# A change to a kernel

A Trainium2 kernel in raw Bass. Each change is traced through the code before it is run; then its result is given, and at the end why.

## The inputs

From the reference program:

~~~python
D_MODEL = 1024
BATCH = 1
SEQ = 256
DEPTH = 2
MEM_LEN = 256
EPS = 1e-6
RW_HEAD = 64
RW_HEADS = D_MODEL // RW_HEAD
RW_DECAY_LORA = 64
RW_AAA_LORA = 64
RW_MV_LORA = 32
RW_GN_EPS = 64e-5
GDN_HEAD = 128
GDN_HEADS = D_MODEL // GDN_HEAD
GDN_CONV = 4
GDN_CHUNK = 64
MLA_HEADS = 8
MLA_HEAD = D_MODEL // MLA_HEADS
MLA_Q_RANK = 256
MLA_KV_RANK = 256
IDX_HEADS = 8
IDX_HEAD = 64
TOPK_MAX = 256
Q_BLOCK = 128
XA_HEADS = 4
XA_HEAD = D_MODEL // XA_HEADS
D_FF = 2816
N_EXPERTS = 8
TOP_K = 2
D_FF_EXPERT = 3584
N_DENSE = (DEPTH + 1) // 2
N_MOE = DEPTH // 2
A_SPLITS = (D_MODEL, D_MODEL, D_MODEL, RW_DECAY_LORA, RW_AAA_LORA)
B_SPLITS = (3 * D_MODEL, GDN_HEADS, GDN_HEADS)
C_SPLITS = (MLA_Q_RANK, MLA_KV_RANK, IDX_HEAD, IDX_HEADS)
A_IN = sum(A_SPLITS)
B_IN = sum(B_SPLITS)
C_IN = sum(C_SPLITS)
G_IN = 3 * D_MODEL
D_IN = A_IN + B_IN + C_IN + G_IN
kernel_name = 'hybrid_rwkv7_gdn_dsa_moe_block'
~~~

The reference program's inputs, by name, type and shape:

~~~text
x: float32 [1, 256, 1024]
mem: float32 [1, 256, 1024]
norm_mix: float32 [2, 1024]
w_in: float32 [2, 1024, 9944]
rw_mu: float32 [2, 3200]
rw_w0: float32 [2, 1024]
rw_w2: float32 [2, 64, 1024]
rw_a0: float32 [2, 1024]
rw_a2: float32 [2, 64, 1024]
rw_k_k: float32 [2, 1024]
rw_k_a: float32 [2, 1024]
rw_r_k: float32 [2, 16, 64]
rw_gn_g: float32 [2, 1024]
rw_gn_b: float32 [2, 1024]
rw_v0: float32 [1, 1024]
rw_v1: float32 [1, 1024, 32]
rw_v2: float32 [1, 32, 1024]
gdn_conv: float32 [2, 4, 3072]
gdn_A_log: float32 [2, 8]
gdn_dt_bias: float32 [2, 8]
gdn_norm_g: float32 [2, 128]
mla_q_norm: float32 [2, 256]
mla_w_uq: float32 [2, 256, 1024]
mla_kv_norm: float32 [2, 256]
mla_w_uk: float32 [2, 256, 8, 128]
mla_w_uv: float32 [2, 256, 8, 128]
idx_w_q: float32 [2, 256, 512]
idx_k_g: float32 [2, 64]
idx_k_b: float32 [2, 64]
w_mix_out: float32 [2, 1024, 1024]
mem_norm: float32 [1024]
norm_xattn: float32 [2, 1024]
xa_w_q: float32 [2, 1024, 1024]
xa_w_kv: float32 [2, 1024, 2048]
xa_w_o: float32 [2, 1024, 1024]
norm_ffn: float32 [2, 1024]
ffn_w_gate: float32 [1, 1024, 2816]
ffn_w_up: float32 [1, 1024, 2816]
ffn_w_down: float32 [1, 2816, 1024]
moe_router: float32 [1, 1024, 8]
moe_w_gate: float32 [1, 8, 1024, 3584]
moe_w_up: float32 [1, 8, 1024, 3584]
moe_w_down: float32 [1, 8, 3584, 1024]
final_norm: float32 [1024]
~~~

## The kernel

This version passes the check below. Parts that the changes do not touch are left out, as marked.

~~~python
import math
from contextlib import ExitStack
import numpy as np
import concourse.bass as bass
from concourse import mybir
F32 = mybir.dt.float32
ALU = mybir.AluOpType
ACT = mybir.ActivationFunctionType
AX = mybir.AxisListType
P = 128
D = 1024
T = 256
LAYERS = 2
KT = D // P
TT = T // P
EPS = 1e-6
RW_N = 64
RW_CHUNKS = T // RW_N
RW_PAIRS = D // P
# ... lines 20 to 28 left out
DECAY = math.exp(-0.5)
SLOT = 2048
MIX_SLOTS = 4
TAPS = 260
# ... lines 33 to 47 left out
CONSTS = [("ident", 128), ("ones", 128), ("blk", 128), ("maskbd", 128), ("antibd", 128),
          ("maskGA", 128), ("maskGB", 128), ("gdnmask", 256), ("level", 64 * LEVELS), ("eye2", 64),
          ("fill", 512), ("cumask", 512), ("slot", T)]
CCOL, NCONST = {}, 0
# ... lines 52 to 54 left out
def make_consts():
# ... lines 56 to 60 left out
    c = {
        "ident": s == t, "ones": np.ones((P, P)), "blk": same, "maskbd": same, "antibd": ~same,
        "maskGA": np.where(t < 64, strict, incl), "maskGB": np.where(t < 64, incl, strict),
        "gdnmask": np.concatenate([np.where(s < t, -1.0, 0.0), np.where(s <= t, 1.0, 0.0)], 1),
# ... lines 65 to 71 left out
    k = np.arange(T)[None, :]
    c["fill"] = np.concatenate([np.where(k <= q + P * a, 0.0, FILL) for a in range(TT)], 1)
    return np.concatenate([np.asarray(c[n], np.float32).reshape(P, w) for n, w in CONSTS], 1)
# ... lines 75 to 84 stand in the diff
        "w_hi w_lo wb_used f_hi act_f gu_full silu act_t down_full rt_full rt_d rt_e "
        "mo_xT mo_tok mo_m mo_A mo_yb mo_g0 mo_xg mo_used mo_act mo_tr mo_ah mo_al "
        "mo_gat mo_GA mo_gtr mo_GT mo_y mo_sc mo_x").split()
# ... lines 88 to 92 left out
    def inc(self, name):
        self.sent[name] = self.sent.get(name, 0) + 1
        self.latest = name
        return self.sems[name], 1
    def last(self):
        return self.sems[self.latest], self._at(self.latest, self.sent[self.latest])
    def need(self, name, k=1, spare=0, view=None):
        n = self.seen[name, view] = self.seen.get((name, view), 0) + k
        return self._at(name, n - spare) if n > spare else None
# ... lines 102 to 112 left out
def build(nc, x, mem, consts, params, w_in, w2, a2, v1, v2, w_uq, w_uk, w_uv, w_qI, w_mix, xa_q, xa_kv, xa_o,
          ff_g, ff_u, ff_d, router, me_g, me_u, me_d, final_norm, v_first, out):
    ctx = ExitStack()
    with ctx:
        def sb(name, shape):
            return ctx.enter_context(nc.sbuf_tensor(name, shape, F32))
        S = {n: ctx.enter_context(nc.semaphore(n)) for n in SEMS}
        bank = [ctx.enter_context(nc.psum_tensor(f"bank{i}", [P, 512], F32)) for i in range(8)]
# ... lines 121 to 130 left out
        small = sb("small", [P, 80])
# ... lines 132 to 134 left out
        arena = sb("arena", [P, MIXF])
# ... lines 136 to 142 left out
        def area(*shape):
            nonlocal at
            v = view(arena, at, *shape)
            at += math.prod(shape)
            assert at <= MIXF
            return v
# ... lines 149 to 151 left out
        rkv = area(24, T)
        qkv = view(ring, MIX_SLOTS * SLOT, 27, TAPS)
        raw = qkv[:, 0:4]
        branch = rkv[:, 0:KT, :]
# ... lines 156 to 160 left out
        ZR, BKt, Vad, GA, GB, XT = (area(4, 4, P) for _ in range(6))
        vfirst = view(arena, vf_at, KT, T)
        Ym1 = area(4, P)
        def tw(i):
            return tmp[:, 2 * i:2 * i + 2, :]
# ... lines 166 to 172 left out
        gt = area(10, T)
        g8, b8, ab = rkv[:, 16], rkv[:, 17], rkv[:, 18:22]
        gbt = view(arena, 22 * T, TT, 16)
        ab_at = at
        at += 4 * T
# ... lines 178 to 185 stand in the diff
        gR, gV, gS = area(4, P), area(4, P), area(4, P)
        gB = area(2, TT, 4, 64)
        GD_INV = [(gVU[:, i], gW[:, 2 * i:2 * i + 2]) for i in range(2)]
        HALF = (slice(0, 64), slice(64, P))
# ... lines 190 to 195 stand in the diff
            nt = heads2(gNT, n)
            return (nt[0:64, :, 0:64], nt[64:P, :, 64:P]), heads2(gXT, n), *GD_INV[i]
# ... lines 198 to 238 left out
        def C(name, a=0, b=None):
            lo, w = CCOL[name]
            return cs[:, lo + a:lo + (w if b is None else b)]
        def pc(l, name, j=0):
            return par[:, l, PCOL[name] + j:PCOL[name] + j + 1]
        def b4(ap, n=4):
            return ap.unsqueeze(1).to_broadcast([ap.shape[0], n, ap.shape[1]])
        def bk(i, lo=0, w=512):
            return bank[i][:, lo:lo + w]
# ... lines 248 to 251 left out
        def beside(main, side, per=1, turns=None):
            n = 0
            for _ in main or ():
                for _ in range(per):
                    if side is not None and (turns is None or n < turns):
                        next(side, None)
                        n += 1
            if side is not None and turns is None:
                for _ in side:
                    pass
# ... lines 262 to 370 left out
        def _(sp):
# ... lines 372 to 440 left out
        def _(pe):
# ... lines 442 to 452 left out
            def chunk(slots):
                s, _ = pe_s.next(slots)
# ... lines 455 to 589 left out
            def front_rw(cp):
                for p in range(2):
                    j = 2 * cp + p
                    mm(bk(0, p * T, T), wl[0:64, j * P:(j + 1) * P], lora[0:64, :], start=True, stop=True)
                    m = mm(bk(1, p * T, T), wl[64:128, j * P:(j + 1) * P], lora[64:128, :], start=True, stop=True)
# ... lines 595 to 606 stand in the diff
                        mm(bk(0, q * P, P), BK[0:64, 4 * p + q, :], ZR[0:64, s, q, :], start=True, stop=True)
                        m = mm(bk(1, q * P, P), BK[64:128, 4 * p + q, :], ZR[64:128, s, q, :], start=True, stop=True)
                        if q == 3:
                            m.then_inc(S["rw_G"], 1)
                    if p:
                        pe.wait_ge(S["rw_tm"], c.need("rw_tm"))
                    for q in range(4):
                        m = tr(bk(6, q * P, P), BK[:, 4 * p + q, :])
                        if q == 3:
                            m.then_inc(S["rw_tr"], 1)
                    yield
                    pe.wait_ge(S["rw_vv"], c.need("rw_vv"))
                    pe.wait_ge(S["rw_tm"], c.need("rw_tm"))
                    for q in range(4):
                        m = tr(bk(6, q * P, P), VV[:, q, :])
                        if q == 3:
                            m.then_inc(S["rw_tr"], 1)
                    pe.wait_ge(S["rw_N"], c.need("rw_N"))
                pe.wait_ge(S["rw_tm"], c.need("rw_tm"))
# ... lines 626 to 680 left out
            def recur_rw(g):
                heads = [(i, h) for i in range(4) for h in range(2)]
# ... lines 683 to 725 left out
            def front_gd(heads, bufs):
                gt, kq, dec, (b_bc, b_ss, b_kk, b_tr) = bufs
                for h in heads:
                    sel = C("ident")[0:8, h:h + 1].to_broadcast([8, P])
                    mm(bk(b_bc, 0, T), sel, g8[0:8, :], start=True, stop=True)
                    mm(bk(b_bc, T, T), sel, b8[0:8, :], start=True, stop=True).then_inc(S["gd_bc"], 1)
                    pe.wait_ge(S["gd_sq"], c.need("gd_sq"))
                    mm(bk(b_ss), C("ones"), gt[:, 0:2, :], start=True, stop=True).then_inc(S["gd_ss"], 1)
                    yield
                    yield
                    pe.wait_ge(S["gd_fm"], c.need("gd_fm"))
                    for t in range(TT):
                        m = mm(bk(b_kk, 256 * t, 256), gt[:, 3, t * P:(t + 1) * P], kq[:, t], start=True, stop=True)
                        if t:
                            m.then_inc(S["gd_kk"], 1)
                    tr(bk(b_tr, 0, P), gt[:, 3, 0:P])
                    for t in range(TT):
                        m = tr(bk(b_tr, (1 + t) * P, P), qkv[:, 16 + h, t * P:(t + 1) * P])
                        if t:
                            m.then_inc(S["gd_tr"], 1)
                    yield
                    pe.wait_ge(S["gd_N"], c.need("gd_N"))
                    pe.wait_ge(S["gd_tm"], c.need("gd_tm"))
            def gdn(l):
                pe.wait_ge(S["gd_g"], c.need("gd_g"))
                pe.wait_ge(S["gd_ab"], c.need("gd_ab"))
                for t in range(TT):
                    release(tr(bk(4, 16 * t, 8), g8[0:8, t * P:(t + 1) * P]))
                    m = tr(bk(4, 16 * t + 8, 8), b8[0:8, t * P:(t + 1) * P])
                    if t:
                        m.then_inc(S["gd_gT"], 1)
                pe.wait_ge(S["rkv_ready"], c.need("rkv_ready"))
                second = front_gd(range(4, 8), GD_BUFS[0])
                beside(front_gd((0, 2), GD_BUFS[0]), front_gd((1, 3), GD_BUFS[1]))
                beside(invert([gd_set(i, i) for i in range(2)], [heads2(gNT, i) for i in range(2)]), second, 1)
                beside(invert([gd_set(i, 2 + i) for i in range(2)], [heads2(gNT, 2 + i) for i in range(2)]), recur_gd(0))
                beside(recur_gd(1), None)
                gate = gates_beside(side_slot, 4)
                for i in range(4):
                    pe.wait_ge(S["gt_sq"], c.need("gt_sq"))
                    mm(bk(2), C("ones"), gt[:, 0:2, :], start=True, stop=True).then_inc(S["gt_ss"], 1)
                    for _ in range(4):
# ... lines 768 to 773 stand in the diff
                        for i in range(4):
                            m = mm(bk(0, i * P, P), ke[:, 4 * g + i, P:T], gS[:, i, :], start=True, stop=True)
# ... lines 776 to 779 left out
                    for i in range(4):
                        m = mm(bk(1, i * P, P), gXT[:, 4 * g + i, t, :], gR[:, i, :], start=True, stop=True)
# ... lines 782 to 792 left out
                    for i in range(4):
                        o = bk(6, i * P, P)
                        if t:
                            mm(o, gS[:, i, :], qe[:, 4 * g + i, P:T], start=True, stop=False)
                        m = mm(o, gV[:, i, :], gAT[:, 4 * g + i, t, :], start=not t, stop=True)
# ... lines 798 to 1118 left out
            for l in range(LAYERS):
# ... lines 1120 to 1131 left out
                    ffn(FF // 256)
                else:
                    moe_route()
# ... lines 1135 to 1140 stand in the diff
                nc.gpsimd.tensor_tensor(act_parts[1][:, pair, :], sil[:, q % 4], act_parts[0][:, pair, :], ALU.subtract
                                        ).then_inc(S["mo_al"], 1)
        @block.scalar
        def _(act):
            c = Counter(S)
            sc = nc.scalar
            def norm(src, gain, l, dst, x_new=(0, 0)):
                sc.preload_act_table_set("sqrt_and_others")
                for t in range(TT):
# ... lines 1150 to 1152 left out
                    sc.activation(sqj, src[:, t, :], ACT.Square, accum_out=small[:, t:t + 1]).then_inc(*c.inc("norm_ss"))
                act.wait_ge(S["norm_ms"], c.need("norm_ms"))
                act.wait_ge(*c.last())
                sc.activation(small[:, 4:6], small[:, 2:4], ACT.Sqrt).then_inc(*c.inc("norm_sd"))
                if dst is None:
                    return
                for k in range(KT // 2):
# ... lines 1160 to 1162 left out
                    sc.activation(dst[:, k, :], bk(4 + k // 2, (k % 2) * 256, T), ACT.Copy, scale=pc(l, gain, k)).then_inc(*c.inc("feat_ready"))
# ... lines 1164 to 1205 left out
            def side_gates(dst, units):
                for j in range(KT):
                    for _ in range(units - 1):
# ... lines 1209 to 1211 left out
            def gdn_beside():
                for n in range(24):
                    for _ in range(3):
                        yield
                    side_evac(qkv[:, n + 1, 3:3 + T], bk(7, 0, T))
                    yield
                for _ in range(7):
                    yield
                side_evac(qkv[0:8, 25:27, 3:3 + T], bk(7)[0:8].rearrange("p (a b) -> p a b", a=2))
# ... lines 1221 to 1226 left out
            def front_rw(l, cp):
                def values(p):
                    j = 2 * cp + p
                    act.wait_ge(*c.last())
                    sc.activation(VV[0:64, :, 64:128], rkv[0:64, 16 + j, :].rearrange("p (a b) -> p a b", a=4), ACT.Copy).then_inc(*c.inc("act_step"))
# ... lines 1232 to 1237 stand in the diff
                    sc.activation(tmp[:, 0 + p, :], bk(0, p * T, T), ACT.Sigmoid, bias=pc(l, "w0", 2 * cp + p)).then_inc(*c.inc("act_step"))
                    act.wait_ge(*c.last())
                    sc.activation(tmp[:, 6 + p, :], bk(1, p * T, T), ACT.Sigmoid, bias=pc(l, "a0", 2 * cp + p)).then_inc(*c.inc("rw_sig" if p else "act_step"))
                sc.preload_act_table_set("natural_log_exp_and_others")
# ... lines 1242 to 1253 stand in the diff
                sc.activation(tw(1), tw(1), ACT.Exp, scale=DECAY).then_inc(*c.inc("rw_exp"))
                if cp < RW_PAIRS // 2 - 1:
# ... lines 1256 to 1258 left out
                for p in range(2):
                    s = (2 * cp + p) % 4
                    act.wait_ge(S["rw_tr"], c.need("rw_tr"))
                    act.wait_ge(*c.last())
                    sc.activation(BKt[:, s], bk4(6), ACT.Copy).then_inc(*c.inc("rw_tm"))
                    yield
                    act.wait_ge(S["rw_tr"], c.need("rw_tr"))
                    act.wait_ge(*c.last())
                    sc.activation(Vad[:, s], bk4(6), ACT.Copy).then_inc(*c.inc("rw_tm"))
                    if p == 0:
                        values(1)
            def recur_rw(g):
                for q in range(RW_CHUNKS):
                    yield
                    act.wait_ge(S["rc_P2"], c.need("rc_P2"))
# ... lines 1274 to 1276 left out
            def rwkv(l):
# ... lines 1278 to 1284 left out
                if l == 0:
                    sc.dma_start(v_first.rearrange("p (a b) -> p a b", a=KT), rkv[:, 16:24, :]).then_inc(S["mem_dma"], 16)
# ... lines 1287 to 1325 left out
                for i in range(4):
# ... lines 1327 to 1329 left out
                    sc.activation(o, o, ACT.Ln).then_inc(*c.inc("act_step"))
                    act.wait_ge(*c.last())
                    sc.activation(o, o, ACT.Exp, scale=-0.5).then_inc(*c.inc("gn_sd"))
# ... lines 1333 to 1338 left out
            def silu(l, n):
                act.wait_ge(S["raw_free"], 49 * l + 25 + 4 * n + 4)
                act.wait_ge(*c.last())
                sc.activation(qkv[:, 4 * n:4 * n + 4, 0:T], qkv[:, 4 * n:4 * n + 4, 0:T], ACT.Silu).then_inc(*c.inc("rkv_ready" if n == 5 else "act_step"))
            def decays(l):
                a_raw, b_raw = qkv[0:8, 25, 3:3 + T], qkv[0:8, 26, 3:3 + T]
# ... lines 1345 to 1347 left out
                sc.activation(ab[0:8, 0, :], a_raw, ACT.Abs, bias=pc(l, "dt_bias")[0:8]).then_inc(*c.inc("act_step"))
                act.wait_ge(*c.last())
                sc.activation(ab[0:8, 3, :], a_raw, ACT.Relu, bias=pc(l, "dt_bias")[0:8]).then_inc(*c.inc("act_step"))
                act.wait_ge(*c.last())
                sc.activation(small[0:8, 8:9], pc(l, "A_log")[0:8], ACT.Exp).then_inc(*c.inc("act_step"))
                act.wait_ge(*c.last())
                sc.activation(ab[0:8, 1, :], ab[0:8, 0, :], ACT.Exp, scale=-1.0).then_inc(*c.inc("act_step"))
                act.wait_ge(*c.last())
# ... lines 1356 to 1370 stand in the diff
                    act.wait_ge(*c.last())
                    sc.activation(small[:, 32 + h:33 + h], small[:, 24 + h:25 + h], ACT.Exp).then_inc(*c.inc("act_step"))
                    act.wait_ge(*c.last())
                    sc.activation(dec, dec, ACT.Exp).then_inc(*c.inc("gd_dec"))
                    yield
                    yield
                    act.wait_ge(S["gd_tr"], c.need("gd_tr"))
                    act.wait_ge(*c.last())
                    sc.activation(ktm[:, h, :], bk(b_tr, 0, P), ACT.Copy, scale=small[:, 32 + h:33 + h]).then_inc(*c.inc("act_step"))
                    act.wait_ge(*c.last())
                    sc.activation(vtm[:, h].rearrange("p a b -> p (a b)"), bk(b_tr, P, T), ACT.Copy).then_inc(*c.inc("gd_tm"))
                    yield
            def recur_gd(g):
                for t in range(TT):
# ... lines 1385 to 1388 left out
                    act.wait_ge(*c.last())
                    sc.activation(branch[:, 4 * g:4 * g + 4, t * P:(t + 1) * P], bk4(6), ACT.Copy).then_inc(*c.inc("gr_Of"))
# ... lines 1391 to 1398 stand in the diff
                gate = side_gates(gate_gd, 2)
                for i in range(4):
                    act.wait_ge(S["gt_ms"], c.need("gt_ms"))
                    act.wait_ge(*c.last())
                    sc.activation(gt[:, 4:6, :], gt[:, 2:4, :], ACT.Ln).then_inc(*c.inc("act_step"))
                    act.wait_ge(*c.last())
                    sc.activation(gt[:, 6:8, :], gt[:, 4:6, :], ACT.Exp, scale=-0.5).then_inc(*c.inc("gt_sd"))
                    for _ in range(4):
                        next(gate)
                gates(gate_gd)
            def attention(heads, kt, masked, side=None):
                for h in range(heads):
                    act.wait_ge(S["at_max"], c.need("at_max"))
                    for qt in range(TT):
                        src = Lm[:, h % 2, qt * T:(qt + 1) * T] if masked else bk(2 + h % 2, qt * T, T)
                        act.wait_ge(*c.last())
                        sc.activation(Pr[:, h % 2, qt * T:(qt + 1) * T], src, ACT.Exp, bias=amax[:, h % 2, qt:qt + 1], accum_out=asum[:, h % 2, qt:qt + 1]).then_inc(*c.inc("at_exp"))
# ... lines 1416 to 1597 left out
            sc.activation(small[0:1, 78:79], par[0:1, 0, 0:1], ACT.Copy).then_inc(*c.inc("act_step"))
# ... lines 1599 to 1601 left out
            for l in range(LAYERS):
# ... lines 1603 to 1615 left out
                if l == 0:
                    for _ in range(3):
# ... lines 1618 to 1622 left out
            norm(xt, None, 0, None)
        @block.vector
# ... lines 1625 to 1630 stand in the diff
                v.tensor_scalar(small[:, 2:4], small[:, 0:2], 1.0 / D, EPS, ALU.mult, ALU.add).then_inc(*c.inc("norm_ms"))
                dve.wait_ge(*c.last())
                dve.wait_ge(S["norm_sd"], c.need("norm_sd"))
                v.reciprocal(small[:, 6:8], small[:, 4:6]).then_inc(*c.inc("dve_step"))
                dve.wait_ge(*c.last())
                for t in range(TT):
                    if final:
                        if t == 0:
                            dve.wait_ge(S["par_dma"], 64)
                        v.scalar_tensor_tensor(yflat[:, t * D:(t + 1) * D], src[:, t, :], small[:, 6 + t:7 + t],
                                                 memf[:, 0:4, :].rearrange("p a b -> p (a b)"), ALU.mult, ALU.mult).then_inc(*c.inc("norm_xn"))
                        dve.wait_ge(*c.last())
                    else:
                        v.tensor_scalar(xn[:, t, :], src[:, t, :], small[:, 6 + t:7 + t], None, ALU.mult).then_inc(*c.inc("norm_xn"))
                        dve.wait_ge(*c.last())
                if not final:
                    c.skip("norm_T", 2)
                    for k in range(KT // 2, KT):
                        if k % 2 == 0:
                            dve.wait_ge(S["norm_T"], c.need("norm_T"))
                        v.tensor_scalar(dst[:, k, :], bk(4 + k // 2, (k % 2) * 256, T), pc(l, gain, k), None, ALU.mult).then_inc(*c.inc("feat_half"))
                        dve.wait_ge(*c.last())
            def pad_raw():
                v.memset(qkv[:, 0:25, 0:3], 0.0).then_inc(*c.inc("dve_step"))
                dve.wait_ge(*c.last())
            def convs(l):
                for n in range(24):
                    dst = qkv[:, n, 0:T]
                    dve.wait_ge(S["proj_evac"], c.need("proj_evac"))
                    v.tensor_scalar(dst, qkv[:, n + 1, 0:T], pc(l, "conv", n), None, ALU.mult).then_inc(*c.inc("dve_step"))
# ... lines 1661 to 1668 left out
            def gated(g, first, last):
                c.skip("proj_evac", KT)
                for i in range(2):
                    t = slice(4 * i, 4 * i + 4)
                    dve.wait_ge(S["gate_sig"], c.need("gate_sig"))
                    v.tensor_tensor(yacc[:, t, :] if first else branch[:, t, :], g[:, t, :], branch[:, t, :], ALU.mult).then_inc(*c.inc("dve_step"))
                    dve.wait_ge(*c.last())
                    if not first:
                        v.tensor_tensor(yacc[:, t, :], yacc[:, t, :], branch[:, t, :], ALU.add).then_inc(*c.inc("merged" if last and i else "dve_step"))
                        dve.wait_ge(*c.last())
            def inverted(sets, corners=False):
                q4 = lambda ap: ap.rearrange("p (a b) -> p a b", a=4)
                for b in range(LEVELS):
                    for i, (nt, xt_, vu, w) in enumerate(sets):
                        dve.wait_ge(S["inv_F"], c.need("inv_F"))
                        v.tensor_tensor(q4(w[:, b % 2, :]), q4(bk(2 + i, 0, T)), b4(C("level", 64 * b, 64 * b + 64)), ALU.mult).then_inc(*c.inc("inv_W"))
# ... lines 1685 to 1690 left out
                        v.tensor_copy(gB[0:64, i, 0], q4(bk(2 + i, 0, T)[0:64])).then_inc(*c.inc("inv_W"))
# ... lines 1692 to 1695 left out
                        v.tensor_copy(xt_[0:64, :, 64:P], q4(bk(2 + i, 0, T)[0:64])).then_inc(*c.inc("inv_W"))
# ... lines 1697 to 1699 left out
            def front_rw(l, cp):
                j = 2 * cp
                s = j % 4
# ... lines 1703 to 1712 stand in the diff
                    dve.wait_ge(*c.last())
                v.scalar_tensor_tensor(kx, bon, 1.0, k_, ALU.add, ALU.mult).then_inc(*c.inc("dve_step"))
                dve.wait_ge(*c.last())
                for p in range(2):
                    v.scalar_tensor_tensor(bon[:, p, :], r_[:, p, :], pc(l, "r_k", j + p), kx[:, p, :], ALU.mult, ALU.mult).then_inc(*c.inc("rw_bon" if p else "dve_step"))
                    dve.wait_ge(*c.last())
                yield
                v.tensor_tensor_scan(cum.rearrange("p a b -> p (a b)"), C("cumask"), sig.rearrange("p a b -> p (a b)"), 0.0, ALU.mult, ALU.add).then_inc(*c.inc("dve_step"))
                dve.wait_ge(*c.last())
# ... lines 1722 to 1729 stand in the diff
                dve.wait_ge(S["rw_sqrt"], c.need("rw_sqrt"))
                v.tensor_tensor(kk, kk, nrm, ALU.mult).then_inc(*c.inc("dve_step"))
                dve.wait_ge(*c.last())
                v.tensor_tensor(icl, kk, icl, ALU.mult).then_inc(*c.inc("dve_step"))
                dve.wait_ge(*c.last())
                dve.wait_ge(S["rw_exp"], c.need("rw_exp"))
                for lo in (0, 64):
                    p_ = slice(lo, lo + 64)
                    za, zb = slice(lo, lo + 64), slice(64 - lo, 128 - lo)
                    f = lambda ap: ap[p_].rearrange("p a (b c) -> p (a b) c", b=4)
                    zr = ZR[p_, s:s + 2].rearrange("p a b c -> p (a b) c")
                    v.tensor_tensor(BK[p_, :, za], f(icl), f(cum), ALU.mult).then_inc(*c.inc("dve_step"))
# ... lines 1742 to 1750 stand in the diff
                    dve.wait_ge(*c.last())
                yield
                for p in range(2):
                    dve.wait_ge(S["rw_G"], c.need("rw_G"))
                    v.tensor_tensor(GA[:, s + p], bk4(0), b4(C("maskGA")), ALU.mult).then_inc(*c.inc("dve_step"))
                    dve.wait_ge(*c.last())
                    v.tensor_tensor(GB[:, s + p], bk4(1), b4(C("maskGB")), ALU.mult).then_inc(*c.inc("rw_N"))
                    dve.wait_ge(*c.last())
                    yield
            def rwkv(l):
                pad_raw()
                for n in range(25):
                    dst = rkv[:, n, :] if n < 24 else lora
                    dve.wait_ge(S["proj_evac"], c.need("proj_evac"))
                    v.tensor_tensor(dst, raw[:, n % 4, 2:258], raw[:, n % 4, 3:259], ALU.subtract).then_inc(*c.inc("dve_step"))
                    dve.wait_ge(*c.last())
                    v.scalar_tensor_tensor(dst, dst, pc(l, "mu", n), raw[:, n % 4, 3:259], ALU.mult, ALU.add).then_inc(*c.inc("raw_free"))
                    dve.wait_ge(*c.last())
                for p_, o_ in (HALF, HALF[::-1]):
                    v.memset(XT[p_, :, :, o_], 0.0).then_inc(*c.inc("dve_step"))
                    dve.wait_ge(*c.last())
                if l:
                    dve.wait_ge(S["mem_dma"], 48)
                    for j in range(KT):
                        d = tmp[:, 2 + j % 2, :]
                        v.tensor_tensor(d, vfirst[:, j, :], rkv[:, 16 + j, :], ALU.subtract).then_inc(*c.inc("dve_step"))
                        dve.wait_ge(*c.last())
                        dve.wait_ge(S["vres_sig"], c.need("vres_sig"))
                        v.tensor_tensor(d, d, tmp[:, j % 2, :], ALU.mult).then_inc(*c.inc("dve_step"))
                        dve.wait_ge(*c.last())
                        v.tensor_tensor(rkv[:, 16 + j, :], rkv[:, 16 + j, :], d, ALU.add).then_inc(*c.inc("vres_done"))
                        dve.wait_ge(*c.last())
                for lo in (0, 64):
                    v.memset(VV[lo:lo + 64, :, lo:lo + 64], 0.0).then_inc(*c.inc("dve_step"))
# ... lines 1785 to 1804 left out
                    v.scalar_tensor_tensor(o, b2(GN_BANK[i]), -1.0 / 64, o, ALU.mult, ALU.add).then_inc(*c.inc("dve_step"))
# ... lines 1806 to 1812 left out
                for i in range(4):
                    o = branch[:, 2 * i:2 * i + 2, :]
                    dve.wait_ge(S["gn_sd"], c.need("gn_sd"))
                    v.tensor_tensor(o, o, tmp[:, 2 * i:2 * i + 2, :], ALU.mult).then_inc(*c.inc("dve_step"))
# ... lines 1817 to 1820 left out
                    v.tensor_tensor(o, o, rkv[:, 8 + 2 * i:10 + 2 * i, :], ALU.add).then_inc(*c.inc("gn_y" if i == 3 else "dve_step"))
                    dve.wait_ge(*c.last())
                dve.wait_ge(S["gd_abs"], c.need("gd_abs"))
                v.tensor_tensor(ab[0:8, 2, :], ab[0:8, 2, :], ab[0:8, 3, :], ALU.add).then_inc(*c.inc("dve_step"))
                dve.wait_ge(*c.last())
                v.tensor_scalar(ab[0:8, 2, :], ab[0:8, 2, :], small[0:8, 8:9], -1.0, ALU.mult, ALU.mult).then_inc(*c.inc("dve_step"))
                dve.wait_ge(*c.last())
                for t in range(TT):
                    s = slice(t * P, t * P + P)
                    v.tensor_tensor_scan(g8[0:8, s], C("ones")[0:8, :], ab[0:8, 2, s], 0.0, ALU.mult, ALU.add).then_inc(*c.inc("gd_g" if t else "dve_step"))
                    dve.wait_ge(*c.last())
                gated(gate_rw, True, False)
            def recur_rw(g):
# ... lines 1834 to 1839 left out
                for q in range(RW_CHUNKS):
                    dve.wait_ge(S["rc_U"], c.need("rc_U"))
                    for h, p_ in enumerate(HALF):
                        v.tensor_copy(Vad[p_, :, q, p_], q4(3)[p_]).then_inc(*c.inc("rc_UV" if h else "dve_step"))
                        dve.wait_ge(*c.last())
                    yield
                    if q < RW_CHUNKS - 1:
                        dve.wait_ge(S["rc_S"], c.need("rc_S"))
                        if q:
                            v.tensor_tensor(Stmp, q4(4), Sst[q % 2], ALU.add).then_inc(*c.inc("dve_step"))
                            dve.wait_ge(*c.last())
                        v.tensor_tensor(Sst[(q + 1) % 2], Stmp if q else q4(4), wc[:, :, q:q + 1].to_broadcast([P, 4, 64]), ALU.mult).then_inc(*c.inc("rc_Sn"))
                        dve.wait_ge(*c.last())
# ... lines 1853 to 1870 stand in the diff
                        dve.wait_ge(*c.last())
                    v.tensor_scalar(small[:, 24 + h:25 + h], gbt[:, 0, h:h + 1], -1.0, bk(b_bc, P - 1, 1), ALU.mult, ALU.add).then_inc(*c.inc("gd_dif"))
# ... lines 1873 to 1898 stand in the diff
                dve.wait_ge(S["rkv_ready"], c.need("rkv_ready", 2))
                dve.wait_ge(S["gd_gT"], c.need("gd_gT"))
# ... lines 1901 to 1908 stand in the diff
                beside(inverted([gd_set(i, 2 + i) for i in range(2)], True), recur_gd(0))
                beside(recur_gd(1), None)
                dve.wait_ge(S["gr_Of"], c.need("gr_Of", 4))
                for i in range(4):
                    o = branch[:, 2 * i:2 * i + 2, :]
                    v.tensor_tensor(gt[:, 0:2, :], o, o, ALU.mult).then_inc(*c.inc("gt_sq"))
                    dve.wait_ge(*c.last())
                    dve.wait_ge(S["gt_ss"], c.need("gt_ss"))
                    v.tensor_scalar(gt[:, 2:4, :], t2(bk(2)), 1.0 / P, EPS, ALU.mult, ALU.add).then_inc(*c.inc("gt_ms"))
                    dve.wait_ge(*c.last())
                    dve.wait_ge(S["gt_sd"], c.need("gt_sd"))
                    v.scalar_tensor_tensor(o, o, pc(l, "gdn_norm"), gt[:, 6:8, :], ALU.mult, ALU.mult).then_inc(*c.inc("gn_y" if i == 3 else "dve_step"))
                    dve.wait_ge(*c.last())
                gated(gate_gd, False, False)
            def recur_gd(g):
                for t in range(TT):
                    src = vtm[:, 4 * g:4 * g + 4, t, :]
                    if t == 0:
                        dve.wait_ge(S["gd_tm"], c.need("gd_tm", 4))
                    else:
                        dve.wait_ge(S["gr_in"], c.need("gr_in"))
                        v.tensor_tensor(gR, src, bk4(0), ALU.subtract).then_inc(*c.inc("dve_step"))
# ... lines 1931 to 1951 left out
                        v.tensor_tensor(Lm[:, h % 2, :], bk(2 + h % 2), neg, ALU.add).then_inc(*c.inc("dve_step"))
# ... lines 1953 to 1966 left out
            def cross():
# ... lines 1968 to 1972 left out
                def scaled(h):
                    dve.wait_ge(S["at_exp"], c.need("at_exp", 2))
                    v.reciprocal(ainv[:, h % 2, :], asum[:, h % 2, :]).then_inc(*c.inc("dve_step"))
                    dve.wait_ge(*c.last())
                    for qt in range(TT):
                        s = slice(qt * T, qt * T + T)
                        v.tensor_scalar(Pr[:, h % 2, s], Pr[:, h % 2, s], ainv[:, h % 2, qt:qt + 1], None, ALU.mult).then_inc(*c.inc("at_p" if qt else "dve_step"))
                        dve.wait_ge(*c.last())
# ... lines 1981 to 1990 left out
                v.scalar_tensor_tensor(kI, bk(3, 0, T), -1.0 / 64, kI, ALU.mult, ALU.add).then_inc(*c.inc("dve_step"))
# ... lines 1992 to 2034 left out
                v.tensor_scalar(negm, score, (FILL + TAKEN) / 2, -1.0, ALU.is_le, ALU.add).then_inc(*c.inc("dve_step"))
# ... lines 2036 to 2086 left out
                v.tensor_copy(lg, bk(3, 0, 16).rearrange("p (a b) -> p a b", a=2)).then_inc(*c.inc("dve_step"))
                dve.wait_ge(*c.last())
                def first_max(src, m, s):
                    v.tensor_reduce(m, src, AX.X, ALU.max).then_inc(*c.inc("dve_step"))
                    dve.wait_ge(*c.last())
                    v.tensor_tensor(s, src, m.unsqueeze(2).to_broadcast([P, TT, NE]), ALU.is_equal).then_inc(*c.inc("dve_step"))
# ... lines 2093 to 2096 left out
                    v.scalar_tensor_tensor(s, cum, 1.0, s, ALU.is_equal, ALU.mult).then_inc(*c.inc("dve_step"))
# ... lines 2098 to 2100 left out
                v.scalar_tensor_tensor(l2, s1, -1e30, lg, ALU.mult, ALU.add).then_inc(*c.inc("dve_step"))
# ... lines 2102 to 2111 left out
                v.tensor_scalar(p2, e2, 1.0, None, ALU.add).then_inc(*c.inc("dve_step"))
# ... lines 2113 to 2115 left out
                v.tensor_tensor(p2, e2, p1, ALU.mult).then_inc(*c.inc("dve_step"))
                dve.wait_ge(*c.last())
                v.tensor_tensor(s1, s1, p1.unsqueeze(2).to_broadcast([P, TT, NE]), ALU.mult).then_inc(*c.inc("dve_step"))
                dve.wait_ge(*c.last())
                v.tensor_tensor(s2, s2, p2.unsqueeze(2).to_broadcast([P, TT, NE]), ALU.mult).then_inc(*c.inc("dve_step"))
                dve.wait_ge(*c.last())
                v.tensor_tensor(gates[:, :, :], s1, s2, ALU.add).then_inc(*c.inc("dve_step"))
# ... lines 2123 to 2138 left out
            def moe():
                def lo():
# ... lines 2141 to 2271 left out
~~~

## The check

Each version is built for the chip and then run in the instruction-level simulator with its race detector on. The run must end, and the outputs must be finite and agree with the reference within bounds. A version can fail by a data race, a semaphore race, a deadlock, NaN or inf, wrong values, a read of memory that it has not written, or a refusal by the build. The simulator fills memory that was never written with NaN and refuses most reads of bytes that still belong to an earlier tile.

## Change 1, to the kernel above

~~~diff
--- before.py
+++ after.py
@@ -75,10 +75,10 @@
 SEMS = ("in_dma par_dma mem_dma wl_dma slot0 slot1 slot2 slot3 slot4 slot5 weights_used "
         "dve_step act_step norm_ss norm_ms norm_sd norm_xn norm_T feat_ready feat_half x_new "
         "proj_full proj_evac raw_free gate_sig rkv_ready vlow_full vlow vres_full vres_sig vres_done "
-        "rw_lora rw_sig rw_cum rw_exp rw_kksq rw_bon rw_sums rw_nrm rw_sqrt rw_vv rw_fm rw_tr rw_G rw_tm rw_N "
+        "rw_lora rw_sig rw_cum rw_exp rw_kk rw_kksq rw_bon rw_sums rw_nrm rw_sqrt rw_dec rw_fp rw_vv rw_fm rw_tr rw_G rw_tm rw_N "
         "inv_F inv_W inv_V inv_VU inv_XT rc_P1 rc_R rc_U rc_UV rc_P2 rc_S rc_Sn rc_Of "
         "gn_m gn_sq gn_v gn_var gn_sd gn_y merged "
-        "gd_ab gd_abs gd_g gd_gT gd_sq gd_ss gd_nrm gd_sqrt gd_bc gd_eg gd_fm gd_kk gd_dif gd_dec gd_N gd_tr gd_tm "
+        "gd_ab gd_abs gd_g gd_gT gd_sq gd_ss gd_sqrt gd_pool gd_bc gd_eg gd_fm gd_kk gd_dif gd_dec gd_N gd_tr gd_tm "
         "gr_in gr_R gr_V gr_Vs gr_S gr_Ss gr_O gr_Of gt_sq gt_ss gt_ms gt_sd "
         "ml_sq ml_ss ml_ms ml_sd ml_n kI_m kI_v kI_var kI_ms kI_sd kI_n ix_full ix_rl ix_free "
         "at_L at_max at_exp at_p at_T at_PT at_O at_Of mix_full "
@@ -178,8 +178,9 @@
         ke, qe = area(8, T), area(8, T)
         kq = area(TT, 2, P)
         dec = area(TT, P)
-        gNT, gXT, gAT = area(8, TT, P), area(8, TT, P), area(8, TT, P)
-        gate_gd = gNT.rearrange("p a b c -> p (a b c)").rearrange("p (a b) -> p a b", a=KT)
+        gNA, gXT = area(8, TT, 2, P), area(8, TT, P)
+        gNT, gAT = gNA[:, :, :, 0, :], gNA[:, :, :, 1, :]
+        gate_gd = gNA.rearrange("p a b c d -> p (a b c d)")[:, 0:KT * T].rearrange("p (a b) -> p a b", a=KT)
         ktm, vtm = area(8, P), area(8, TT, P)
         inv_at = at
         gVU, gW = area(2, 4, P), view(arena, ab_at, 4, T)
@@ -190,6 +191,8 @@
         gt_b = view(arena, inv_at, 10, T)
         kq_b, dec_b = view(arena, ab_at, TT, 2, P), view(arena, ab_at + 512, TT, P)
         GD_BUFS = [(gt, kq, dec, (0, 1, 1, 6)), (gt_b, kq_b, dec_b, (2, 3, 4, 5))]
+        def set_free(h):
+            return h if h > 4 else h - 1
         def rw_set(i, n):
             return (GA[0:64, n, :, 0:64], GB[64:P, n, :, 64:P]), XT[:, n], *RW_INV[i]
         def gd_set(i, n):
@@ -595,12 +598,13 @@
                 m.then_inc(S["rw_lora"], 1)
                 yield
                 pe.wait_ge(S["rw_kksq"], c.need("rw_kksq"))
-                mm(bk(6), C("blk"), tw(4), start=True, stop=True)
+                mm(bk(6), C("blk"), tw(4), start=True, stop=True).then_inc(S["rw_nrm"], 1)
                 pe.wait_ge(S["rw_bon"], c.need("rw_bon"))
                 mm(bk(0), C("blk"), tw(5), start=True, stop=True).then_inc(S["rw_sums"], 1)
                 yield
                 yield
                 pe.wait_ge(S["rw_fm"], c.need("rw_fm"))
+                pe.wait_ge(S["rw_fp"], c.need("rw_fp"))
                 for p in range(2):
                     s = (2 * cp + p) % 4
                     for q in range(4):
@@ -768,6 +772,7 @@
                         next(gate)
                 pe.wait_ge(S["gn_y"], c.need("gn_y"))
             def recur_gd(g):
+                pe.wait_ge(S["gd_pool"], c.need("gd_pool", 4))
                 for t in range(TT):
                     if t:
                         pe.wait_ge(S["gr_Ss"], c.need("gr_Ss"))
@@ -1135,6 +1140,31 @@
                     moe()
         @block.gpsimd
         def _(pool):
+            def reads(l, cp):
+                j, n = 2 * cp, 4 * l + cp
+                pool.wait_ge(S["rw_dec"], n + 1)
+                if n > 1:
+                    pool.wait_ge(S["rc_P2"], RW_CHUNKS * (n // 2))
+                for lo in (0, 64):
+                    p_, zb = slice(lo, lo + 64), slice(64 - lo, 128 - lo)
+                    f = lambda ap: ap[p_].rearrange("p a (b c) -> p (a b) c", b=4)
+                    i = nc.gpsimd.tensor_tensor(ZR[p_, j % 4:j % 4 + 2].rearrange("p a b c -> p (a b) c")[:, :, zb],
+                                                f(rkv[:, j:j + 2, :]), f(tw(2)), ALU.mult)
+                i.then_inc(S["rw_fp"], 1)
+            def scaled(l, h):
+                n = 8 * l + h
+                gt, kq, dec, _ = GD_BUFS[1 if h in (1, 3) else 0]
+                t2 = lambda ap: ap.rearrange("p (a b) -> p a b", a=2)
+                pool.wait_ge(S["gd_fm"], n + 1)
+                nc.gpsimd.tensor_tensor(ke[:, h, :], gt[:, 3, :], gt[:, 2, :], ALU.mult)
+                nc.gpsimd.tensor_tensor(t2(qe[:, h, :]), kq[:, :, 1, :], t2(gt[:, 2, :]), ALU.mult)
+                pool.wait_ge(S["gd_N"], n + 1)
+                nc.gpsimd.tensor_tensor(gAT[:, h], gAT[:, h], b4(C("gdnmask", P, 2 * P), 2), ALU.mult).then_inc(S["gd_pool"], 1)
+            for l in range(LAYERS):
+                for cp in range(RW_PAIRS // 2):
+                    reads(l, cp)
+                for h in range(8):
+                    scaled(l, h)
             for q in range(2 * NE * STEPS):
                 pool.wait_ge(S["mo_ah"], q + 1)
                 pair = slice(2 * (q % 4), 2 * (q % 4) + 2)
@@ -1232,6 +1262,9 @@
                     act.wait_ge(*c.last())
                     sc.activation(VV[64:128, :, 0:64], rkv[64:128, 16 + j, :].rearrange("p (a b) -> p a b", a=4), ACT.Copy).then_inc(*c.inc("rw_vv"))
                 values(0)
+                act.wait_ge(S["rw_kk"], c.need("rw_kk"))
+                act.wait_ge(*c.last())
+                sc.activation(tw(4), tw(6), ACT.Square).then_inc(*c.inc("rw_kksq"))
                 act.wait_ge(S["rw_lora"], c.need("rw_lora"))
                 for p in range(2):
                     act.wait_ge(*c.last())
@@ -1242,12 +1275,14 @@
                 yield
                 act.wait_ge(S["rw_nrm"], c.need("rw_nrm"))
                 act.wait_ge(*c.last())
-                sc.activation(tw(4), tw(4), ACT.Ln).then_inc(*c.inc("act_step"))
+                sc.activation(tw(4), bank[6][:, :].rearrange("p (a b) -> p a b", a=2), ACT.Ln, bias=small[:, 76:77]).then_inc(*c.inc("act_step"))
                 act.wait_ge(*c.last())
                 sc.activation(tw(4), tw(4), ACT.Exp, scale=-0.5).then_inc(*c.inc("rw_sqrt"))
                 act.wait_ge(S["rw_cum"], c.need("rw_cum"))
+                if 4 * l + cp:
+                    act.wait_ge(S["rw_fp"], 4 * l + cp)
                 act.wait_ge(*c.last())
-                sc.activation(tw(2), tw(1), ACT.Exp, scale=-DECAY).then_inc(*c.inc("act_step"))
+                sc.activation(tw(2), tw(1), ACT.Exp, scale=-DECAY).then_inc(*c.inc("rw_dec"))
                 act.wait_ge(*c.last())
                 sc.activation(tw(0), tw(0), ACT.Exp, scale=-DECAY).then_inc(*c.inc("act_step"))
                 act.wait_ge(*c.last())
@@ -1356,15 +1391,19 @@
                 sc.activation(ab[0:8, 2, :], ab[0:8, 1, :], ACT.Ln, bias=1.0).then_inc(*c.inc("gd_abs"))
                 act.wait_ge(*c.last())
                 sc.activation(b8[0:8, :], b_raw, ACT.Sigmoid).then_inc(*c.inc("gd_ab"))
-            def front_gd(heads, bufs):
+            def front_gd(l, heads, bufs):
                 gt, kq, dec, (b_bc, b_ss, b_kk, b_tr) = bufs
                 for h in heads:
+                    act.wait_ge(*c.last())
+                    sc.activation(gt[:, 0:2, :], qkv[:, h:h + 9:8, 0:T], ACT.Square).then_inc(*c.inc("gd_sq"))
                     act.wait_ge(S["gd_bc"], c.need("gd_bc"))
+                    if h > 1:
+                        act.wait_ge(S["gd_pool"], 8 * l + set_free(h))
                     act.wait_ge(*c.last())
                     sc.activation(gt[:, 2, :], bk(b_bc, 0, T), ACT.Exp).then_inc(*c.inc("gd_eg"))
-                    act.wait_ge(S["gd_nrm"], c.need("gd_nrm"))
-                    act.wait_ge(*c.last())
-                    sc.activation(gt[:, 4:6, :], gt[:, 4:6, :], ACT.Ln).then_inc(*c.inc("act_step"))
+                    act.wait_ge(S["gd_ss"], c.need("gd_ss"))
+                    act.wait_ge(*c.last())
+                    sc.activation(gt[:, 4:6, :], bk(b_ss).rearrange("p (a b) -> p a b", a=2), ACT.Ln, bias=small[:, 76:77]).then_inc(*c.inc("act_step"))
                     act.wait_ge(*c.last())
                     sc.activation(gt[:, 6:8, :], gt[:, 4:6, :], ACT.Exp, scale=-0.5).then_inc(*c.inc("gd_sqrt"))
                     act.wait_ge(S["gd_dif"], c.need("gd_dif"))
@@ -1391,8 +1430,9 @@
                     yield
             def gdn(l):
                 sc.preload_act_table_set("natural_log_exp_and_others")
-                second = front_gd(range(4, 8), GD_BUFS[0])
-                beside(front_gd((0, 2), GD_BUFS[0]), front_gd((1, 3), GD_BUFS[1]))
+                act.wait_ge(S["gd_g"], l + 1)
+                second = front_gd(l, range(4, 8), GD_BUFS[0])
+                beside(front_gd(l, (0, 2), GD_BUFS[0]), front_gd(l, (1, 3), GD_BUFS[1]))
                 beside(inverted([gd_set(i, i) for i in range(2)], True), second, 1)
                 beside(inverted([gd_set(i, 2 + i) for i in range(2)], True), recur_gd(0))
                 beside(recur_gd(1), None)
@@ -1625,6 +1665,8 @@
         def _(dve):
             c = Counter(S)
             v = nc.vector
+            v.memset(small[:, 76:77], EPS).then_inc(*c.inc("dve_step"))
+            dve.wait_ge(*c.last())
             def norm(src, gain=None, l=0, dst=None):
                 final = dst is None
                 dve.wait_ge(S["norm_ss"], c.need("norm_ss", 2))
@@ -1703,10 +1745,8 @@
                 r_, k_, v_ = (rkv[:, 8 * i + j:8 * i + j + 2, :] for i in range(3))
                 sig, cum, dec_, icl, nrm, bon, kk, kx = (tw(i) for i in range(8))
                 for p in range(2):
-                    v.tensor_scalar(kk[:, p, :], k_[:, p, :], pc(l, "k_k", j + p), None, ALU.mult).then_inc(*c.inc("dve_step"))
-                    dve.wait_ge(*c.last())
-                v.tensor_tensor(nrm, kk, kk, ALU.mult).then_inc(*c.inc("rw_kksq"))
-                dve.wait_ge(*c.last())
+                    v.tensor_scalar(kk[:, p, :], k_[:, p, :], pc(l, "k_k", j + p), None, ALU.mult).then_inc(*c.inc("rw_kk" if p else "dve_step"))
+                    dve.wait_ge(*c.last())
                 dve.wait_ge(S["rw_sig"], c.need("rw_sig"))
                 for p in range(2):
                     v.tensor_scalar(bon[:, p, :], icl[:, p, :], -1.0, pc(l, "k_a", j + p), ALU.add, ALU.mult).then_inc(*c.inc("dve_step"))
@@ -1722,8 +1762,6 @@
                 v.tensor_tensor(sig, cum, sig, ALU.subtract).then_inc(*c.inc("rw_cum"))
                 dve.wait_ge(*c.last())
                 dve.wait_ge(S["rw_sums"], c.need("rw_sums"))
-                v.tensor_scalar(nrm, bank[6][:, :].rearrange("p (a b) -> p a b", a=2), EPS, None, ALU.add).then_inc(*c.inc("rw_nrm"))
-                dve.wait_ge(*c.last())
                 v.tensor_tensor(k_, bank[0][:, :].rearrange("p (a b) -> p a b", a=2), v_, ALU.mult).then_inc(*c.inc("dve_step"))
                 dve.wait_ge(*c.last())
                 yield
@@ -1742,9 +1780,7 @@
                     dve.wait_ge(*c.last())
                     v.tensor_tensor(BK[p_, :, zb], f(kx), f(cum), ALU.mult).then_inc(*c.inc("dve_step"))
                     dve.wait_ge(*c.last())
-                    v.scalar_tensor_tensor(zr[:, :, za], f(kk), -1.0, f(sig), ALU.mult, ALU.mult).then_inc(*c.inc("dve_step"))
-                    dve.wait_ge(*c.last())
-                    v.tensor_tensor(zr[:, :, zb], f(r_), f(dec_), ALU.mult).then_inc(*c.inc("rw_fm" if lo else "dve_step"))
+                    v.scalar_tensor_tensor(zr[:, :, za], f(kk), -1.0, f(sig), ALU.mult, ALU.mult).then_inc(*c.inc("rw_fm" if lo else "dve_step"))
                     dve.wait_ge(*c.last())
                 for p in range(2):
                     v.tensor_copy(wc[:, s + p, :], dec_[:, p, 63:T:64]).then_inc(*c.inc("dve_step"))
@@ -1853,18 +1889,11 @@
                         right_side()
                     yield
                 dve.wait_ge(S["rc_P2"], c.need("rc_P2", RW_CHUNKS))
-            def front_gd(heads, bufs):
+            def front_gd(l, heads, bufs):
                 t2 = lambda ap: ap.rearrange("p (a b) -> p a b", a=2)
                 gt, kq, dec, (b_bc, b_ss, b_kk, b_tr) = bufs
                 for h in heads:
                     q_, k_ = qkv[:, h, 0:T], qkv[:, 8 + h, 0:T]
-                    v.tensor_tensor(gt[:, 0, :], q_, q_, ALU.mult).then_inc(*c.inc("dve_step"))
-                    dve.wait_ge(*c.last())
-                    v.tensor_tensor(gt[:, 1, :], k_, k_, ALU.mult).then_inc(*c.inc("gd_sq"))
-                    dve.wait_ge(*c.last())
-                    dve.wait_ge(S["gd_ss"], c.need("gd_ss"))
-                    v.tensor_scalar(gt[:, 4:6, :], t2(bk(b_ss)), EPS, None, ALU.add).then_inc(*c.inc("gd_nrm"))
-                    dve.wait_ge(*c.last())
                     dve.wait_ge(S["gd_eg"], c.need("gd_eg"))
                     for t in range(TT):
                         v.tensor_scalar(dec[:, t, :], bk(b_bc, t * P, P), gbt[:, t, h:h + 1], 0.0, ALU.subtract, ALU.min).then_inc(*c.inc("dve_step"))
@@ -1873,26 +1902,19 @@
                     dve.wait_ge(*c.last())
                     yield
                     dve.wait_ge(S["gd_sqrt"], c.need("gd_sqrt"))
+                    if h > 1:
+                        dve.wait_ge(S["gd_pool"], 8 * l + set_free(h))
                     v.tensor_tensor(gt[:, 3, :], k_, gt[:, 7, :], ALU.mult).then_inc(*c.inc("dve_step"))
                     dve.wait_ge(*c.last())
                     v.scalar_tensor_tensor(kq[:, :, 1, :], t2(q_), P ** -0.5, t2(gt[:, 6, :]), ALU.mult, ALU.mult).then_inc(*c.inc("dve_step"))
                     dve.wait_ge(*c.last())
-                    v.tensor_tensor(kq[:, :, 0, :], t2(gt[:, 3, :]), t2(bk(b_bc, T, T)), ALU.mult).then_inc(*c.inc("dve_step"))
-                    dve.wait_ge(*c.last())
-                    v.tensor_tensor(ke[:, h, :], gt[:, 3, :], gt[:, 2, :], ALU.mult).then_inc(*c.inc("dve_step"))
-                    dve.wait_ge(*c.last())
-                    v.tensor_tensor(t2(qe[:, h, :]), kq[:, :, 1, :], t2(gt[:, 2, :]), ALU.mult).then_inc(*c.inc("gd_fm"))
+                    v.scalar_tensor_tensor(kq[:, :, 0, :], t2(gt[:, 3, :]), -1.0, t2(bk(b_bc, T, T)), ALU.mult, ALU.mult).then_inc(*c.inc("gd_fm"))
                     dve.wait_ge(*c.last())
                     yield
                     dve.wait_ge(S["gd_kk"], c.need("gd_kk"))
                     dve.wait_ge(S["gd_dec"], c.need("gd_dec"))
-                    m = gt[:, 8:10, :].rearrange("p t (b c) -> p t b c", b=2)
-                    v.tensor_tensor(m, bk(b_kk).rearrange("p (a b c) -> p a b c", a=2, b=2),
-                                      dec.unsqueeze(2).to_broadcast([P, TT, 2, P]), ALU.mult).then_inc(*c.inc("dve_step"))
-                    dve.wait_ge(*c.last())
-                    v.tensor_tensor(gNT[:, h], m[:, :, 0, :], b4(C("gdnmask", 0, P), 2), ALU.mult).then_inc(*c.inc("dve_step"))
-                    dve.wait_ge(*c.last())
-                    v.tensor_tensor(gAT[:, h], m[:, :, 1, :], b4(C("gdnmask", P, 2 * P), 2), ALU.mult).then_inc(*c.inc("gd_N"))
+                    v.tensor_tensor(gNA[:, h], bk(b_kk).rearrange("p (a b c) -> p a b c", a=2, b=2),
+                                      dec.unsqueeze(2).to_broadcast([P, TT, 2, P]), ALU.mult).then_inc(*c.inc("gd_N"))
                     dve.wait_ge(*c.last())
                     yield
             def gdn(l):
@@ -1901,8 +1923,8 @@
                 v.tensor_copy(gbt, bk(4, 0, 32).rearrange("p (a b) -> p a b", a=2)).then_inc(*c.inc("dve_step"))
                 dve.wait_ge(*c.last())
                 t2 = lambda ap: ap.rearrange("p (a b) -> p a b", a=2)
-                second = front_gd(range(4, 8), GD_BUFS[0])
-                beside(front_gd((0, 2), GD_BUFS[0]), front_gd((1, 3), GD_BUFS[1]))
+                second = front_gd(l, range(4, 8), GD_BUFS[0])
+                beside(front_gd(l, (0, 2), GD_BUFS[0]), front_gd(l, (1, 3), GD_BUFS[1]))
                 v.memset(gXT[64:P, :, :, 0:64], 0.0).then_inc(*c.inc("dve_step"))
                 dve.wait_ge(*c.last())
                 beside(inverted([gd_set(i, i) for i in range(2)], True), second, 1)
~~~

### Trace

1. Hunks in order.
- SEMS: adds `rw_kk`, `rw_dec`, `rw_fp`, `gd_pool`; drops `gd_nrm`.
- Layout: `gNT` and `gAT` become interleaved halves of `gNA` [P, 8, TT, 2, P]; `gate_gd` is its first KT*T = 2048 columns.
- `set_free(h)` is added.
- PE `front_rw`: `rw_nrm` on the bank 6 matmul; a wait on `rw_fp`.
- PE `recur_gd`: waits 4 more `gd_pool`.
- Pool: `reads` (ZR) and `scaled` (`ke`, `qe`, mask of `gAT`).
- ACT `front_rw`: Square of `tw(6)`, Ln straight from bank 6, waits on `rw_fp`, signals `rw_dec`.
- ACT `front_gd`: Square into `gt[:, 0:2, :]`, wait on `gd_pool`, Ln straight from `b_ss`.
- ACT `gdn`: waits `gd_g`.
- DVE: memset of `small[:, 76:77]`; the moved operations go; `kq[:, :, 0, :]` takes the minus sign; one write of `gNA[:, h]`, without `gdnmask`.

2. Semaphore names. Every use of `gd_nrm` goes: the ACT wait and the DVE increment. Four names added and one removed give three more semaphores; the Trainium skill's overview gives 256 per core, and the list stays below that.

3. Layout. Old size: 3*2048 columns. New size: 4096 + 2048, the same. Within `gNA` a head steps 512 columns and t steps 256, so (head, t) still merges, as 2*256 = 512. `gate_gd` now covers `gNT` and `gAT` of heads 0-3. Are those dead when the gates land? ACT makes `side_gates(gate_gd, 2)` after `beside(recur_gd(1), None)`, and heads 0-3 are read in `recur_gd(0)`. This closes.

4. Is the missing strict mask on `gNT` a fault? The old mask gave -1 for s < t and 0 elsewhere. The sign now comes from `v.scalar_tensor_tensor(kq[:, :, 0, :], ..., -1.0, ...)`. In `inverted` each level's product is multiplied by `C("level", 64 * b, ...)`. With X block diagonal at that level, the off-diagonal block of N times X uses only N's own off-diagonal block, so the upper part and diagonal can drop out there. The 64-wide corner has s < 64 <= t, all inside the old mask. The level table itself is left out. `dec` is clamped by `ALU.min` with 0.0 before Exp, so the unmasked half stays finite. No fault shows.

5. `gAT`: DVE writes it raw with `gd_N`; Pool waits `gd_N` n + 1, multiplies in place by the inclusive half, and increments `gd_pool`. PE needs 4 before `recur_gd(0)` and 8 before `recur_gd(1)`; layer 1 needs 12 and 16. Three Pool instructions share one increment. The Trainium skill's GPSIMD page says a core starts an instruction after its share of the last, and completion needs all eight cores, so the third completion covers the first two. All operands are in SBUF, as GPSIMD requires.

6. `reads`: n = 0, 1 fill ZR slots 0-1 and 2-3 with only `rw_dec`. n = 2 reuses 0-1 and waits `rc_P2` >= 4, one recurrence; n = 4 waits 8; n = 7 waits 12. Two instructions on partition halves, the increment on the second: the completion rule of step 5 covers cores 0-3 as well. ACT overwrites `tw(2)` only after `rw_fp` >= 4l + cp, all earlier reads. PE needs both `rw_fm` and `rw_fp`. DVE writes only the `za` half, Pool only `zb`. Could it deadlock? DVE's own ZR writes must already follow the same recurrence, so the Pool wait adds no visible cycle; PE's emission of `rc_P2` is left out.

7. ACT in `front_rw`. `tw(4)` is written by Square after `rw_kk`; DVE's last read of `nrm` and PE's read of the previous trip precede it (DVE order, `rw_nrm`). Ln reads bank 6 after `rw_nrm`; PE's next bank 6 write waits `rw_fm`, which follows `rw_sqrt`. This closes. The bias column is written first on DVE, and ACT passes `norm_ms` before it is used.

8. ACT in `front_gd`. `qkv[:, h:h + 9:8, 0:T]` selects h and h + 8, both two-row operands. `gt[:, 0:2, :]` is reused after ACT has waited `gd_ss` of the earlier head. Bank `b_ss` is read by Ln before `gd_sqrt`; for set 0 it is bank 1, also `b_kk`, which PE writes after `gd_fm`, after `gd_sqrt`. For the first head, ACT waits `gd_g` l + 1, the same point from which PE's `gd_bc` previously let ACT write `gt[:, 2, :]`. `gate_rw`'s place is left out; slots 0-1 cannot be checked against it.

9. Reuse of the buffer sets by Pool. `set_free` gives h=2: 1, h=3: 2, h=4: 3, h=5: 5, h=6: 6, h=7: 7. Sets: 0 for heads 0, 2, 4-7; 1 for heads 1, 3. Head 2 follows head 0 (count 1), head 3 follows 1 (count 2), head 4 follows 2 (count 3), head 5 follows 4 (count 5). Front against front is right.

10. Who else writes set 1's bytes? `gt_b = view(arena, inv_at, 10, T)` and `kq_b` at `ab_at`. But `gVU` is allocated at `inv_at` and `gW = view(arena, ab_at, 4, T)`. `GD_INV[0]` has `gW[:, 0:2]`, columns `ab_at` to `ab_at` + 512, exactly `kq_b`. `gVU[:, 1]` is `inv_at` + 512 to + 1024, exactly `gt_b` slots 2 and 3. Formerly DVE alone read those slots for `ke` and `qe`, before its inversion work in program order.

11. Now Pool reads them for head 3: `ke` reads `gt_b[:, 3, :]`, `gt_b[:, 2, :]`; `qe` reads `kq_b[:, :, 1, :]`, columns `ab_at` + 128 to 256 at t = 0. Pool reaches these after head 2's `gd_N` and mask multiply. DVE, after `gd_N` of head 3, runs the `gXT` memset and `inverted`, whose first write for b = 0, i = 0 is `w[:, 0, :]`, `ab_at` to `ab_at` + 256. Does something order Pool's read before it?

12. DVE waits `inv_F` from PE. PE got there after `gd_N` and `gd_tm` of head 3, raised by DVE and ACT; neither follows Pool's head 3. The `gd_pool` waits in force are 2 (head 3's front) and, in `second`, 3 for head 4; a wait on 4 or more comes with head 5 (5) or `recur_gd(0)` on PE. Left-out lines cannot name `gd_pool`, which did not exist before, and the diff adds no other wait. So the `qe` read and the `gW` write are unordered, and the same holds for `ke` against the first write of `gVU[:, 1]`.

13. Is it also close in time? The GPSIMD page puts two-input work near 2.6 cycles per element, so each 256-column operation costs roughly half a microsecond plus dispatch; Pool still has head 2's mask and head 3's two products when DVE finishes head 3's single multiply, memset and the first inversion product. The overlap is plausible.

14. Ranking: the counts, sign, banks and layout hold. The fault met first is in layer 0 at the start of the first inversion: Pool's head 3 read of `kq_b` against DVE's write of `gW`, with no wait between. A data race is forecast; wrong `qe` values would be its consequence, and a deadlock is not indicated.

Verdict before the run: it fails with a data race (chance of passing: 14 in 100).

### Result

The version failed with a data race.

~~~text
RaceCondition: Single-core race (core 0)
WRITE(arena) without proper synchronization with prior op READ(arena) which is Pool instruction #24, but this WRITE is only synchronized with Pool instructions through #19.
Prior Instruction I-27471 :  PL TensorTensor out=[dt.float32@arena_set+12544:[[28608, 128], [1, 256]]] in=[dt.float32@arena_set+8832:[[28608, 128], [256, 2], [1, 128]], dt.float32@arena_set+24320:[[28608, 128], [1, 256]]] op=AluOpType.mult 
Current Instruction I-33865 : DVE TensorTensor wait:S[inv_F]>=49 out=[dt.float32@arena_set+8704:[[28608, 128], [1, 256]]] in=[dt.float32@bank2_set:[[512, 128], [1, 256]], dt.float32@cs_set+1152:[[2880, 128], [0, 4], [1, 64]]] op=AluOpType.mult  update:S[inv_W]++1
~~~

## Trying a fix

Steps 10 to 12 found it. The Pool READ is head 3's `qe` product: output 12544 is `qe[:, 3]`, input 8832 is `kq_b[:, :, 1, :]`. The DVE WRITE at 8704 is `gW`. Before its first inversion, DVE needs `gd_pool` at `8 * l + 4`.

~~~diff
--- before.py
+++ after.py
@@ -1926,4 +1926,5 @@
                 second = front_gd(l, range(4, 8), GD_BUFS[0])
                 beside(front_gd(l, (0, 2), GD_BUFS[0]), front_gd(l, (1, 3), GD_BUFS[1]))
+                dve.wait_ge(S["gd_pool"], 8 * l + 4)
                 v.memset(gXT[64:P, :, :, 0:64], 0.0).then_inc(*c.inc("dve_step"))
                 dve.wait_ge(*c.last())
~~~

The fourth `gd_pool` increment of a layer completes head 3, so its reads of `kq_b` and `gt_b` precede DVE's writes to `gW`; ACT's inversion writes likely follow through PE. Pool needs only `gd_fm` and `gd_N`, already sent by DVE, so no cycle arises. Heads 4 to 7 use set 0, outside these bytes. The remaining risk is a second fault, in left-out lines or in layer 1, hidden by this early stop. Chance of passing: 85 in 100.

The patched version passed the check.

The patched version passed the check and was not run on a chip. The pass confirms that one DVE wait closes the reported pair. The patch cures the fault and keeps the whole change. It orders somewhat more than the fault needs: head 3's mask and the `gXT` memset, which do not touch the disputed bytes, now fall under the wait too. That ACT's inversion writes follow through PE was a guess at left-out lines; the pass supports it, but the printed code does not show it.

## Why change 1 failed

The deciding rule is in the Trainium skill's architecture overview: engines run in parallel and are ordered only by semaphores. Before the change, DVE did these reads itself and waited `c.last()` after each, so its own program order put them ahead of the inversion. The later wait on `inv_F` carries no order from Pool's head 3 products: the message puts the read at Pool instruction #24 and the write's order at #19. A chip could be harmed too, with wrong `qe`; not run.

The trace in hindsight. The forecast was right, by the right cause. Steps 10 to 12 decided it, and they hold. The result settles the `qe` pair of step 12. The second pair there, `ke` against `gVU`, is not named by the message. Step 4 rested on the left-out level table, step 6 on left-out `rc_P2` and ZR lines, and step 8 on the place of `gate_rw`; the pass in the simulator supports all three, on the chip not run. The overlap in time of step 13 is an estimate.

To carry over. When reads move to another engine, check every later writer of those bytes, including writes through other views of the same arena bytes such as `gW` over `kq_b`, and not only the next trip of the same loop that a guard such as `set_free` covers.
